# A change to a kernel

A Trainium2 kernel in raw Bass. Each change is traced through the code before it is run; then its result is given, and at the end why.

## The inputs

From the reference program:

~~~python
D_MODEL = 1024
BATCH = 1
SEQ = 512
DEPTH = 1
MIX_WIDTH = D_MODEL
ATTN_WIDTH = D_MODEL // 2
GDN_WIDTH = MIX_WIDTH - ATTN_WIDTH
DIFF_HEAD_DIM = 128
DIFF_QK_DIM = DIFF_HEAD_DIM // 2
DIFF_HEADS = ATTN_WIDTH // DIFF_HEAD_DIM
ATTN_BLOCK = 128
GDN_HEAD_DIM = 128
GDN_HEADS = GDN_WIDTH // GDN_HEAD_DIM
CONV_WIDTH = 4
GDN_CHUNK = 64
IN_COLS = 3 * ATTN_WIDTH + 4 * GDN_WIDTH + 2 * GDN_HEADS
N_KEYS = 128
N_EXPERTS = N_KEYS * N_KEYS
PEER_HEADS = 8
PEER_TOPK = 16
PEER_KEY_DIM = 256
PEER_HALF = PEER_KEY_DIM // 2
PEER_BLOCK = 128
MOD_CHUNKS = 6
NORM_EPS = 1e-6
NEG_INF = -1e30
kernel_name = "hymba_diffattn_gdn_peer_layer"
_drawn_inputs = setup_inputs
def setup_inputs(seed: int = 0) -> dict:
    key = jax.random.key(seed)
    ks = jax.random.split(key, 24)
    D = D_MODEL
    def nrm(k, shape, scale):
        return jax.random.normal(k, shape, jnp.float32) * scale
    dt = jnp.exp(jax.random.uniform(ks[10], (DEPTH, GDN_HEADS), jnp.float32,
                                    minval=math.log(1e-3), maxval=math.log(1e-1)))
    return {
        "x": nrm(ks[0], (BATCH, SEQ, D), 1.0),
        "c": nrm(ks[1], (BATCH, D), 1.0),
        "w_mod": nrm(ks[2], (DEPTH, D, MOD_CHUNKS * D), 0.5 * D ** -0.5),
        "b_mod": nrm(ks[3], (DEPTH, MOD_CHUNKS * D), 0.01),
        "pre_mix_gain": 1.0 + nrm(ks[4], (DEPTH, D), 0.02),
        "post_mix_gain": 1.0 + nrm(ks[5], (DEPTH, D), 0.02),
        "pre_ffn_gain": 1.0 + nrm(ks[6], (DEPTH, D), 0.02),
        "post_ffn_gain": 1.0 + nrm(ks[7], (DEPTH, D), 0.02),
        "w_in": nrm(ks[8], (DEPTH, D, IN_COLS), D ** -0.5),
        "conv_w": nrm(ks[9], (DEPTH, CONV_WIDTH, 3 * GDN_WIDTH), CONV_WIDTH ** -0.5),
        "a_log": jnp.log(jax.random.uniform(ks[11], (DEPTH, GDN_HEADS), jnp.float32,
                                             minval=1.0, maxval=16.0)),
        "dt_bias": dt + jnp.log(-jnp.expm1(-dt)),
        "lambda_q1": nrm(ks[12], (DEPTH, DIFF_QK_DIM), 0.1),
        "lambda_k1": nrm(ks[13], (DEPTH, DIFF_QK_DIM), 0.1),
        "lambda_q2": nrm(ks[14], (DEPTH, DIFF_QK_DIM), 0.1),
        "lambda_k2": nrm(ks[15], (DEPTH, DIFF_QK_DIM), 0.1),
        "attn_norm_gain": 1.0 + nrm(ks[16], (DEPTH, DIFF_HEAD_DIM), 0.02),
        "gdn_norm_gain": 1.0 + nrm(ks[17], (DEPTH, GDN_HEAD_DIM), 0.02),
        "w_out": nrm(ks[18], (DEPTH, MIX_WIDTH, D), MIX_WIDTH ** -0.5),
        "w_query": nrm(ks[19], (DEPTH, D, PEER_HEADS * PEER_KEY_DIM), D ** -0.5),
        "sub_keys": nrm(ks[20], (DEPTH, PEER_HEADS, 2, N_KEYS, PEER_HALF), PEER_HALF ** -0.5),
        "expert_down": nrm(ks[21], (DEPTH, N_EXPERTS, D), D ** -0.5),
        "expert_up": nrm(ks[22], (DEPTH, N_EXPERTS, D), D ** -0.5),
    }
def setup_inputs(seed=0):
    import zlib
    import numpy as np
    out = dict(_drawn_inputs(seed))
    spreads = {}
    factors = {'post_ffn_gain': 8.0, 'lambda_q2': 4.591, 'gdn_norm_gain': 3.018}
    for name, (base, spread) in spreads.items():
        noise = np.random.default_rng([zlib.crc32(name.encode()), seed]).standard_normal(out[name].shape)
        drawn = base * np.exp(spread * noise) if base else spread * noise
        out[name] = __import__('jax').numpy.asarray(drawn.astype(out[name].dtype))
    for name, factor in factors.items():
        out[name] = (out[name] * factor).astype(out[name].dtype)
    return out
~~~

## The kernel

This version passes the check below. Parts that the changes do not touch are left out, as marked.

~~~python
import math
from contextlib import ExitStack
import concourse.bass as bass
from concourse import mybir
F32 = mybir.dt.float32
F32R = mybir.dt.float32r
BF16 = mybir.dt.bfloat16
I32 = mybir.dt.int32
U32 = mybir.dt.uint32
ALU = mybir.AluOpType
ACT = mybir.ActivationFunctionType
AX_X = mybir.AxisListType.X
P = 128
D = 1024
SEQ = 512
KD = D // P
NB = SEQ // P
H = 4
HD = 128
QK = 64
CH = 64
NCH = SEQ // CH
EPS = 1e-6
NEG = -1e30
LOWEST = -3.4e38
LAMBDA_INIT = 0.8 - 0.6 * math.exp(0.0)
# ... lines 27 to 29 left out
T_VA, T_Z, T_KQ, T_GDN, T_OUT, T_QUERY = 0, 4, 8, 16, 28, 36
SLOT0 = T_KQ + 2
N_MOD = 48
# ... lines 33 to 42 left out
OH = 4
TOK4 = 4
def mod_order(m):
# ... lines 46 to 52 stand in the diff
    x1_dram = nc.dram_tensor("x1_scratch", (NB, P, D), F32).ap()
    with ExitStack() as ctx:
        def sem(name):
            return ctx.enter_context(nc.semaphore(name))
        cursor = [17408]
        def at(name, shape, dt, offset=None):
            size = 2 if dt == BF16 else 4
            for n in shape[1:]:
                size *= n
            offset = cursor[0] if offset is None else offset
            cursor[0] = offset + (size + 31) // 32 * 32
            assert cursor[0] <= 229344, (name, cursor[0])
            return nc.alloc_sbuf_tensor_at(name, shape, dt, offset=offset)
# ... lines 66 to 74 left out
        gate_m = at("gate_m", [P, D], F32)
        gate_f = at("gate_f", [P, D], F32)
# ... lines 77 to 80 left out
        act_hi = at("act_hi", [P, KD, SEQ], F32R)
        act_lo = at("act_lo", [P, KD, SEQ], F32R)
# ... lines 83 to 85 left out
        kdec = at("kdec", [P, NB, 512], F32)
        modx = at("modx", [P, 4, D], F32, phase)
        l2r = at("l2r", [P, 8, SEQ], F32, phase)
        modr = at("modr", [P, 4, D], F32)
        onat = at("onat", [P, NB, D], F32, cursor[0] - 4 * D * 4)
# ... lines 91 to 94 left out
        osq = at("osq", [P, NB * D], F32, kq)
        va = at("va", [P, NB, 512], F32)
        zs = at("zs", [P, NB, 512], F32)
        qkvT = at("qkvT", [P, 12, SEQ], F32)
# ... lines 99 to 101 left out
        TT = at("TT", [P, NB, 512], F32)
        PM = at("PM", [P, NB, 512], F32)
        after_t = cursor[0]
        bias = at("bias", [P, 2, 512], F32, t_base)
# ... lines 106 to 110 left out
        vbeta = at("vbeta", [P, NB, 512], F32, after_t)
        c_row = at("c_row", [P, D], F32, after_t + D * 4)
        masks = at("masks", [P, 10, P], F32)
        state = at("state", [P, 512], F32)
        vnew = at("vnew", [P, 512], F32)
        ones = at("ones", [P, P], F32, cursor[0] - 512 * 4)
        mrow = at("mrow", [P, 576], F32, cursor[0] + 3 * P * 4)
# ... lines 118 to 121 left out
        baT = at("baT", [8, SEQ], F32, kq + 2 * H * SEQ * 4 - SEQ * 4)
        baw_hi = at("baw_hi", [P, KD, 8], F32R, after_t + 2048)
        baw_lo = at("baw_lo", [P, KD, 8], F32R)
        xij = at("xij", [P, 2, P], I32, after_t)
        LT = at("LT", [P, NB, 512], F32, acts)
# ... lines 127 to 141 stand in the diff
        ssq = small[:, 4:8]
        rstd = small[:, 8:12]
        ssq2 = small[:, 32:40]
# ... lines 145 to 154 stand in the diff
        cursor[0] = phase
        S = at("S", [P, NB, 2 * PH, P], F32)
        stage = at("stage", [P, P, P], F32)
        keys = at("keys", [P, 2 * PH, P], F32, cursor[0] - P * P * 4)
        qTs = at("qTs", [P, 2, SEQ], F32)
        hfl2 = at("hfl2", [P, 2, SEQ], F32)
        cursor[0] = phase + (32 + 64) * 1024
# ... lines 162 to 164 left out
        cursor[0] = cand_at + OH * TOK4 * 2 * P * 4
# ... lines 166 to 182 left out
        cursor[0] = phase
# ... lines 184 to 199 left out
        s_modu = sem("mod_used")
# ... lines 201 to 213 left out
        s_silu = sem("silu_done")
# ... lines 215 to 223 left out
        s_sq = sem("qk_squares")
        s_l2 = sem("qk_norm_sums")
        s_l2r = sem("qk_norm_roots")
# ... lines 227 to 231 left out
        s_mx = sem("attn_max")
# ... lines 233 to 235 left out
        s_ptc = sem("attn_transposed_copied")
# ... lines 237 to 244 left out
        s_row = sem("gdn_decay_rows")
        s_du = sem("gdn_decay_args")
        s_de = sem("gdn_decay_exp")
        s_kg = sem("gdn_grams")
# ... lines 249 to 255 left out
        s_pp = sem("inv_P")
        s_pc = sem("inv_P_copied")
        s_tt = sem("inv_update")
# ... lines 259 to 270 stand in the diff
        s_omr = sem("head_roots")
        s_on = sem("heads_normed")
        s_oT = sem("o_transposed")
        s_ohi = sem("o_hi")
        s_olo = sem("o_lo")
# ... lines 276 to 310 left out
        def _(sp):
            dq = sp.dma_start
            dq(c_row[:], c.partition_broadcast(P)).then_inc(s_crow, 16)
            for b in range(NB):
                dq(xn[:, b, :], x[b]).then_inc(s_x, 16)
            for dst, src in [(gaincol[:], gain_cols), (modbcol[:], mod_bias_col), (baw[:], ba_w)]:
                dq(dst, src).then_inc(s_c, 16)
            def load_mod(m):
                if m >= 4:
                    sp.wait_ge(s_modu, m - 3)
                if m == 16:
                    sp.wait_ge(s_xT, KD)
                ring = modr if m < 16 else modx
                dq(ring[:, m % 4, :], mod_tiles[m]).then_inc(s_modl[m % 4], 16)
            def load_raw(n, src):
                if n >= RAW:
                    sp.wait_ge(s_lo, n - RAW + 1)
                dq(raw[:, n % RAW, :], src).then_inc(s_raw[n % RAW], 16)
            for m in range(16):
                load_mod(m)
# ... lines 331 to 337 stand in the diff
                dq(dst, src).then_inc(s_hc, 16)
            for n in range(4, T_OUT):
                load_raw(n, in_tiles[n])
                for m in range(2 * n + 8, min(2 * n + 10, N_MOD)):
# ... lines 342 to 348 stand in the diff
                load_raw(T_QUERY + n, query_tiles[n])
            sp.wait_ge(s_x1, NB)
            for b in range(NB):
                dq(x1_dram[b], xn[:, b, :]).then_inc(s_x1o, 16)
            sp.wait_ge(s_hlo, 2 * KD)
            sp.wait_ge(s_x1o, 16 * NB)
            dq(keys[:], keys_t).then_inc(s_key, 16)
# ... lines 356 to 359 left out
            def down_tiles(t0, count, gates_of=None):
                with sp.Fori(0, count // 4) as i:
                    for j in range(4):
                        t = i * 4 + (t0 + j)
                        sp.wait_ge(s_act, t + 1)
                        dq(act_dram[t], aout[:, j % 2, :]).then_inc(s_ast[j % 2], 16)
                        sp.wait_ge(s_lo, t + (T_DOWN + AHEAD - RAW + 1))
# ... lines 367 to 373 left out
            for b in range(NB):
# ... lines 375 to 378 left out
                sp.wait_ge(s_gev, RING + 32 * (b + 1))
                down_tiles(START[b] + BUILD + lead, STORE, b)
            done = START[b] + BUILD + STORE
            sp.wait_ge(s_gst, 16 * STORE * NB)
            for r in range(2):
                sp.wait_ge(s_ast[r], 16 * (done // 2))
# ... lines 385 to 405 left out
            for b in range(NB):
                sp.wait_ge(s_yo, b + 1)
                dq(out[b], yo[:, b, :]).then_inc(s_out, 16)
            sp.wait_ge(s_out, 16 * NB)
        @block.gpsimd
        def _(pool):
# ... lines 412 to 426 left out
            def lo(n, j):
                pool.wait_ge(s_hi, n + 1)
                g.tensor_tensor(wlo[:, j % SPLIT, :], raw[:, j % RAW, :],
                                whi[:, j % SPLIT, :].bitcast(F32), ALU.subtract).then_inc(s_lo, 1)
            def lows(t0, t1):
                with pool.Fori(0, (t1 - t0) // RAW) as i:
                    for j in range(RAW):
                        lo(i * RAW + (t0 + j), t0 + j)
            def lows_and_onehots(t0, b):
                with pool.Fori(0, BUILD // RAW) as i:
                    for j in range(RAW):
                        lo(i * RAW + (t0 + j), t0 + j)
                        for r in range(2):
                            slot = 2 * j + r
                            pool.wait_ge(s_oh, i * 8 + (32 * b + slot + 1))
                            tok = bass.ds(i * 32 + slot * TOK4, TOK4)
                            g.tensor_tensor(ohI[:, slot % OH * TOK4:(slot % OH + 1) * TOK4, 1, :],
# ... lines 444 to 451 stand in the diff
                lows_and_onehots(t, b)
                lows(t + BUILD, t + BUILD + REST[b])
            lows(t + BUILD + REST[b], T_ALL - 3)
# ... lines 455 to 457 left out
        def _(act):
            sc = nc.scalar
            def hi(n):
# ... lines 461 to 463 left out
                sc.copy(whi[:, n % SPLIT, :], raw[:, n % RAW, :]).then_inc(s_hi, 1)
# ... lines 465 to 467 left out
            for b in range(NB):
                sc.activation(qkvT[:, 0:2, :], xn[:, b, :].rearrange("p (a n) -> p a n", a=2),
                              ACT.Square, accum_out=ssq[:, b:b + 1]).then_inc(s_ssq, 1)
                act.wait_ge(s_ssq, b + 1)
            act.wait_ge(s_msq, 1)
            sc.activation(rstd, rstd, ACT.Sqrt).then_inc(s_rt, 1)
            act.wait_ge(s_c, 16 * 3)
            sc.copy(baw_hi[:], baw[:]).then_inc(s_bas, 1)
            act.wait_ge(s_xij, 1)
            def shifted(half, buf):
                for k in range(KD + 1):
                    if k < KD:
                        act.wait_ge(s_xT, KD * half + k + 1)
                        act.wait_ge(s_cols, k // 2 + 1 if half == 0 else 5)
                        if k >= 2:
                            act.wait_ge(s_hlo, KD * half + k - 1)
                        sc.activation(buf[:, k % 2, :], bank[(6, 0)[half] + k % 2][:], ACT.Identity,
                                      bias=bcol[:, half, k:k + 1],
                                      scale=acol[:, half, k:k + 1]).then_inc(s_hf, 1)
                    if k >= 1:
                        act.wait_ge(s_hf, KD * half + k)
# ... lines 489 to 502 left out
            def kq_copy(n):
                act.wait_ge(s_used, n + 1)
                h = (n - T_KQ) // 2
                dst, scale = (qaT, QK ** -0.5) if (n - T_KQ) % 2 else (kaT, 1.0)
                sc.mul(dst[:, h, :], bank[n % 2][:], scale).then_inc(s_kq, 1)
# ... lines 508 to 512 left out
            sc.activation(lam[:, 0:2], lam[:, 0:2], ACT.Exp).then_inc(s_lame, 1)
# ... lines 514 to 518 left out
            sc.activation(g16(G_SP), g16(G_SP), ACT.Ln, bias=1.0).then_inc(s_g1e, 1)
            def exps(i):
                act.wait_ge(s_mx, i + 1)
                n = (i % NB + 1) * P
                for m in range(2):
                    last = sc.activation(pr[:, i % 2, m, 0:n], pr[:, i % 2, m, 0:n], ACT.Exp,
                                         bias=asm[:, i % 2, 2 + m:3 + m],
                                         accum_out=asm[:, i % 2, 4 + m:5 + m])
                last.then_inc(s_ex, 1)
            def copy_t(i):
# ... lines 529 to 532 left out
                sc.copy(pT[:, i % 2, 0:n], bank[6][:, 0:n]).then_inc(s_ptc, 1)
            for s in range(T_OUT - SLOT0):
# ... lines 535 to 537 left out
                if s < H * NB:
                    exps(s)
                if 1 <= s <= H * NB:
                    copy_t(s - 1)
                if s in (10, 14):
                    g = (s - 10) // 4
# ... lines 544 to 556 stand in the diff
            for t in range(NB):
                act.wait_ge(s_du, t + 1)
                sc.activation(QKT[:, t, :], QKT[:, t, :], ACT.Exp)
                last = sc.activation(LM[:, t, :], LM[:, t, :], ACT.Exp, scale=-1.0)
                if t == NB - 1:
                    sc.activation(g16(G_EXP), g16(G_CUM), ACT.Exp)
# ... lines 563 to 568 stand in the diff
                act.wait_ge(s_LT, t + 1)
                sc.copy(LT[:, t, :], bank[4 + t % 2][:]).then_inc(s_LTc, 1)
            for k in range(1, 6):
                for t in range(NB):
                    n = (k - 1) * NB + t
                    act.wait_ge(s_pp, n + 1)
                    if k > 1:
                        act.wait_ge(s_tt, n - NB + 1)
# ... lines 577 to 594 stand in the diff
            for b in range(NB):
                for half in range(2):
                    last = sc.activation(osq[:, (2 * b + half) * 512:(2 * b + half + 1) * 512],
                                         bank[4 * half + b][:], ACT.Square,
                                         accum_out=ssq2[:, 2 * b + half:2 * b + half + 1])
# ... lines 600 to 602 left out
            sc.activation(rstd, rstd, ACT.Sqrt).then_inc(s_rt, 1)
            hi(T_QUERY)
            hi(T_QUERY + 1)
            for b in range(NB):
                act.wait_ge(s_x1, b + 1)
                last = sc.activation(osq[:, b * D:(b + 1) * D], xn[:, b, :], ACT.Square,
                                     accum_out=ssq[:, b:b + 1])
            last.then_inc(s_ssq, 1)
            act.wait_ge(s_msq, 3)
            sc.activation(rstd, rstd, ACT.Sqrt).then_inc(s_rt, 1)
            shifted(1, hfl2)
            for n in range(16):
# ... lines 615 to 617 left out
                sc.copy(qTs[:, n % 2, :], bank[n % 4][:]).then_inc(s_qT, 1)
                hi(T_QUERY + n + 2)
            def down_tiles(t0, count, b=None, first=0):
                def one(i, j, unguarded=False):
# ... lines 622 to 625 left out
                    sc.copy(whi[:, j % SPLIT, :], raw[:, slot, :]).then_inc(s_hi, 1)
# ... lines 627 to 693 left out
        def _(pe):
            mm = nc.tensor.matmul
# ... lines 696 to 746 left out
            def scores(i):
# ... lines 748 to 754 left out
                if i >= 2:
                    pe.wait_ge(s_mx, i - 1)
# ... lines 757 to 761 left out
            def transposes(i):
                pe.wait_ge(s_pd, i + 1)
                if i >= 1:
                    pe.wait_ge(s_ptc, i)
# ... lines 766 to 769 left out
            def values(i):
                h, b = divmod(i, NB)
                pe.wait_ge(s_ptc, i + 1)
                if i >= 1:
                    pe.wait_ge(s_oa, i)
                for j in range(b + 1):
# ... lines 776 to 781 stand in the diff
                if n - 2 < T_GDN:
                    pe.wait_ge(s_kq, n - 2 - T_KQ + 1)
                else:
                    pe.wait_ge(s_conv, n - 2 - T_GDN + 1)
                column_tile(n % SPLIT, bank[n % 2])
                if s < H * NB:
                    scores(s)
                if 1 <= s <= H * NB:
# ... lines 790 to 816 stand in the diff
                if t >= 2:
                    pe.wait_ge(s_L, t - 1)
                for h in range(H):
                    mm(bank[4 + t % 2][:, hs(h)], qkvT[:, 4 + h, blk(t)], qkvT[:, 4 + h, blk(t)],
                       start=True, stop=True)
                for h in range(H):
                    last = mm(bank[6 + t % 2][:, hs(h)], qkvT[:, 4 + h, blk(t)], qkvT[:, h, blk(t)],
                              start=True, stop=True)
                last.then_inc(s_kg, 1)
# ... lines 826 to 833 left out
            pe.wait_ge(s_silu, 3)
# ... lines 835 to 869 left out
            for t in range(NB):
# ... lines 871 to 881 left out
                last.then_inc(s_uw, 1)
# ... lines 883 to 890 left out
            for c in range(NCH):
                t = c // 2
                r = slice(CH * (c % 2), CH * (c % 2) + CH)
                tok = slice(c * CH, (c + 1) * CH)
                pe.wait_ge(s_st, c + 1)
                for h in range(H):
# ... lines 897 to 922 stand in the diff
                    last = nc.tensor.transpose(bank[6 + k % 2][:, blk(b)], onat[:, b, blk(k)], ident[:])
                last.then_inc(s_oT, 1)
            pe.wait_ge(s_olo, KD)
            for n in range(T_OUT, T_QUERY):
                split_wait(n)
                natural_tile(n % SPLIT, n % 4, bank[0:4] if n < T_OUT + 4 else bank[4:8])
# ... lines 929 to 989 left out
            def up_tile(t, j, start, stop):
                pe.wait_ge(s_lo, t + (T_UP + 1))
                pe.wait_ge(s_clo, t + 1)
                for b in range(NB):
                    a = blk(b)
                    for half in range(2):
                        w = slice(half * 512, (half + 1) * 512)
                        o = bank[2 * b + half][:]
                        mm(o, chi[:, j % 2, a], whi[:, j % SPLIT, w], start=start, stop=False,
                           skip_group_check=True)
                        mm(o, chi[:, j % 2, a], wlo[:, j % SPLIT, w], start=False, stop=False,
                           skip_group_check=True)
                        last = mm(o, clo[:, j % 2, a], whi[:, j % SPLIT, w], start=False, stop=stop,
                                  skip_group_check=True)
# ... lines 1004 to 1014 left out
        def _(dve):
            v = nc.vector
            tt, ts, stt = v.tensor_tensor, v.tensor_scalar, v.scalar_tensor_tensor
            def bc(ap16, t):
                return ap16[:, 4 * t:4 * t + 4].unsqueeze(2).to_broadcast([P, H, P])
# ... lines 1020 to 1082 left out
            def low(half, k, buf):
                dve.wait_ge(s_hhi, KD * half + k + 1)
                tt(act_lo[:, k, :], buf[:, k % 2, :], act_hi[:, k, :].bitcast(F32),
                   ALU.subtract).then_inc(s_hlo, 1)
# ... lines 1087 to 1097 left out
            tt(baw_lo[:], baw[:], baw_hi[:].bitcast(F32), ALU.subtract).then_inc(s_bas, 1)
            for m in range(16, 28):
                mod_tile(m)
            def conv(n):
# ... lines 1102 to 1105 left out
                for j in (2, 1, 0):
                    s = 3 - j
                    v.drain()
                    last = stt(out=o[:, s:], in0=ps[:, 0:SEQ - s], scalar=conv_w[:, n, j:j + 1],
                               in1=o[:, s:], op0=ALU.mult, op1=ALU.add)
                last.then_inc(s_conv, 1)
            dve.wait_ge(s_hc, 16 * 5)
            l64 = lam_in.rearrange("p (a n) -> p a n", a=4)
            for m in range(2):
# ... lines 1115 to 1121 stand in the diff
                mod_tile(m)
            dve.wait_ge(s_lame, 1)
            tt(lam[:, 2:3], lam[:, 0:1], lam[:, 1:2], ALU.subtract)
            v.drain()
            ts(lam[:, 2:3], lam[:, 2:3], LAMBDA_INIT, -1.0, ALU.add, ALU.mult)
# ... lines 1127 to 1158 left out
            def difference(i):
# ... lines 1160 to 1167 left out
                stt(out=pr[:, i % 2, 0, 0:n], in0=pr[:, i % 2, 1, 0:n], scalar=a[:, 1:2],
                    in1=pr[:, i % 2, 0, 0:n], op0=ALU.mult, op1=ALU.add).then_inc(s_pd, 1)
            def attn_out(i):
                h, b = divmod(i, NB)
                dve.wait_ge(s_av, i + 1)
                v.tensor_copy(onat[:, b, h * HD:(h + 1) * HD],
                              bank[7][:, 0:HD]).then_inc(s_oa, 1)
# ... lines 1175 to 1189 left out
            v.tensor_copy(gB[:], g16(G_LOG).unsqueeze(2).to_broadcast([P, 16, P])).then_inc(s_gB, 1)
            dve.wait_ge(s_gc, 1)
            v.tensor_copy(g16(G_CUM), bank[7][:, 0:16]).then_inc(s_gcc, 1)
            v.memset(state[:], 0.0).then_inc(s_st, 1)
            v.drain()
# ... lines 1195 to 1221 stand in the diff
                tt(by_head(LM[:, t, :]), by_head(LM[:, t, :]), bc(g16(G_BETA), t),
                   ALU.mult).then_inc(s_L, 1)
                v.drain()
                tt(by_head(PM[:, t, :]), by_head(LM[:, t, :]), mask4(M_FIRST), ALU.mult)
                v.drain()
                tt(by_head(Tm[:, t, :]), ident[:].unsqueeze(1).to_broadcast([P, H, P]),
                   by_head(PM[:, t, :]), ALU.subtract)
            tt(g16(G_BEXP), g16(G_BETA), g16(G_EXP), ALU.mult)
            v.drain()
            for t in range(NB):
# ... lines 1232 to 1234 left out
                tt(by_head(TT[:, t, :]), ident[:].unsqueeze(1).to_broadcast([P, H, P]),
                   by_head(PM[:, t, :]), ALU.subtract).then_inc(s_td, 1)
# ... lines 1237 to 1242 left out
            def masked(n):
# ... lines 1244 to 1246 left out
                tt(by_head(LM[:, t, :]), by_head(LT[:, t, :]), mask4(MT + 1 + k), ALU.mult).then_inc(s_lm, 1)
            def updated(n):
# ... lines 1249 to 1252 left out
                tt(TT[:, t, :], TT[:, t, :], bank[4 + t % 2][:], ALU.subtract).then_inc(s_td, 1)
# ... lines 1254 to 1256 left out
                scaled_vk(t)
            for n in range(5 * NB):
                updated(n)
# ... lines 1260 to 1310 stand in the diff
            ts(rstd, rstd, 1.0 / D, EPS, ALU.mult, ALU.add).then_inc(s_msq, 1)
            inverse_root(2)
            dve.wait_ge(s_xr, 16 * NB)
            for b in range(NB):
                for half in range(2):
                    w = slice(half * 512, (half + 1) * 512)
                    stt(out=xs2[:, b, w], in0=bank[4 * half + b][:], scalar=rstd[:, b:b + 1],
                        in1=gate_m[:, w], op0=ALU.mult, op1=ALU.mult)
                v.drain()
                tt(xn[:, b, :], xn[:, b, :], xs2[:, b, :], ALU.add).then_inc(s_x1, 1)
            dve.wait_ge(s_ssq, NB + 2)
            ts(rstd, ssq, 1.0 / D, EPS, ALU.mult, ALU.add).then_inc(s_msq, 1)
# ... lines 1323 to 1349 left out
            def staged(q0, tok):
                dve.wait_ge(s_glo, q0 + 2)
                for s in range(2):
                    for u2 in range(2):
                        ps = bank[4 + 2 * s + u2][:].rearrange("p (t c i) -> p t c i", t=2, c=2)
                        first = tok + (s * TOK4 + u2 * 2)
# ... lines 1356 to 1359 left out
            def retrieve(b):
# ... lines 1361 to 1386 left out
                for m, (op, arg) in enumerate([(ALU.logical_shift_right, 4), (ALU.bitwise_and, 15)]):
# ... lines 1388 to 1394 left out
                    half = topf[:].rearrange("p (h c) k -> p h c k", c=2)[:, :, m, :]
# ... lines 1396 to 1413 left out
            def onehots(b):
                def one(i, r, free):
                    if free:
                        staged(i * OH + (32 * b + r - OH), i * (OH * TOK4) + (r - OH) * TOK4)
                    def spread(row, s):
                        tok = bass.ds(i * (OH * TOK4) + (r + s) * TOK4, TOK4)
# ... lines 1420 to 1469 left out
            for b in range(NB):
# ... lines 1471 to 1475 left out
                tt(yo[:, b, :], yo[:, b, :], x1[:, b, :], ALU.add).then_inc(s_yo, 1)
def kernel(**inputs):
# ... lines 1478 to 1497 left out
    arrays = {
# ... lines 1499 to 1502 left out
        "gain_cols": np.concatenate([a["pre_mix_gain"], a["pre_ffn_gain"], a["post_mix_gain"],
                                     a["post_ffn_gain"]]).reshape(4, KD, P).transpose(2, 0, 1),
        "in_tiles": np.concatenate([natural_tiles(va), natural_tiles(z),
                                    np.stack([column_tiles(ka), column_tiles(qa)], 1).reshape(8, P, D),
                                    column_tiles(qkv)]),
        "ba_w": ba.reshape(KD, P, 2 * H).transpose(1, 0, 2),
        "conv_col": a["conv_w"][0].reshape(4, 12, P).transpose(2, 1, 0).reshape(P, 48),
# ... lines 1510 to 1516 stand in the diff
        "expert_tiles": np.concatenate([down, up]),
    }
    nc = bacc.Bacc("TRN2", target_bir_lowering=False, num_devices=1)
    feed, args = {}, []
    for name, v in arrays.items():
        v = np.ascontiguousarray(v)
# ... lines 1523 to 1528 left out
~~~

## The check

Each version is built for the chip and then run in the instruction-level simulator with its race detector on. The run must end, and the outputs must be finite and agree with the reference within bounds. A version can fail by a data race, a semaphore race, a deadlock, NaN or inf, wrong values, a read of memory that it has not written, or a refusal by the build. The simulator fills memory that was never written with NaN and refuses most reads of bytes that still belong to an earlier tile. The race detector takes semaphore waits and drains, with what follows from them, as order. Queue order serves between TensorE's matmuls and transposes, except in the row-tile case below; on another engine it does not order a compute instruction's write after an earlier compute instruction's read, whatever the distance. It also counts as data races, when nothing orders them, two engines on one PSUM bank and 32-partition quadrant, reads included; two matmuls from different row tiles of one tiling mode into one bank and quadrant; and two Pool instructions in which different Q7 cores both read or both write the same 16 partitions, the cores being counted from each operand's start partition. A wait on an engine's compute instruction covers its earlier compute instructions. Most reads of SBUF or PSUM bytes last written under another tensor's name are refused, padding included.

## Change 1, to the kernel above

~~~diff
--- before.py
+++ after.py
@@ -46,7 +46,7 @@
     half, r = divmod(m, 24)
     return (3 * half + r % 2, r // 2) if r < 16 else (3 * half + 2, r - 16)
 def build(nc, x, c, mod_tiles, mod_bias_col, gain_cols, in_tiles,
-          ba_w, conv_col, a_log, dt_bias, lambdas, head_gains, out_tiles, query_tiles, keys_t,
+          ba_w, conv_col, a_log, dt_bias, lambdas, head_gain_cols, out_tiles, query_tiles, keys_t,
           expert_tiles, out):
     act_dram = nc.dram_tensor("act_scratch", (N_TILES, P, SEQ), F32).ap()
     gate_dram = nc.dram_tensor("gate_scratch", (N_TILES, P, SEQ), F32).ap()
@@ -127,15 +127,16 @@
         LM = at("LM", [P, NB, 512], F32)
         QKT = at("QKT", [P, NB, 512], F32)
         wT = at("wT", [P, NB, 512], F32)
+        egT = at("egT", [P, NB, 512], F32, cursor[0] - NB * 512 * 4)
         gB = at("gB", [P, 16, P], F32, cursor[0] - NB * 512 * 4)
+        carried = vbeta[:, 0, :]
         M_INCL, M_STRICT, M_U, M_FIRST, MT = 0, 1, 2, 3, 4
         def mask4(m):
             return masks[:, m, :].unsqueeze(1).to_broadcast([P, H, P])
         def by_head(ap):
             return ap.rearrange("p (h n) -> p h n", h=H)
         conv_w = mrow[:, 0:48].rearrange("p (n j) -> p n j", n=12)
-        again = mrow[:, 48:176]
-        ggain = mrow[:, 176:304]
+        hgain = mrow[:, 48:50]
         lam_in = mrow[:, 304:560]
         lam = mrow[:, 560:564]
         eps_t = small[:, 0:1]
@@ -145,10 +146,13 @@
         asm = small[:, 40:52].rearrange("p (s v) -> p s v", s=2)
         mark = small[:, 56:57]
         G_BETA, G_Y, G_AY, G_SP, G_CUM, G_EXP, G_DEC, G_BEXP, G_LOG = range(9)
+        SUM_BANK = [2, 3, 4, 5, 6, 4, 5, 6]
         def g16(i):
             return gsm[:, 16 * i:16 * i + 16]
         g_last = gsm[:, 144:176]
         o_ms = gsm[:, 176:208]
+        def heads(g0):
+            return o_ms.rearrange("p (b g) -> p b g", b=NB)[:, :, g0:g0 + 4]
         alog4 = gsm[:, 208:212]
         dt4 = gsm[:, 212:216]
         bank = [ctx.enter_context(nc.psum_tensor(f"bank{i}", [P, 512], F32)) for i in range(8)]
@@ -259,12 +263,21 @@
         s_td = sem("inv_T_ready")
         s_uw = sem("gdn_uw")
         s_uwc = sem("gdn_uw_copied")
-        s_st0 = sem("scan_state_cleared")
+        s_arg = sem("gdn_decay_differences")
+        s_mk = sem("gdn_decays_masked")
+        s_qg = sem("q_decayed")
+        s_car = sem("scan_state_decayed")
+        s_osq = sem("gdn_head_squares")
+        s_asq = sem("attn_head_squares")
+        s_ams = sem("attn_mean_squares")
+        s_amr = sem("attn_head_roots")
+        s_amd = sem("attn_inverse_roots")
+        s_ona = sem("attn_heads_normed")
         s_wS = sem("scan_wS")
         s_qS = sem("scan_qS")
         s_vn = sem("scan_vnew")
         s_kv = sem("scan_kv")
-        s_qkv = sem("scan_qkv")
+        s_qkv = sem("scan_outputs")
         s_st = sem("scan_state")
         s_oc = sem("scan_out_copied")
         s_oms = sem("head_mean_squares")
@@ -331,7 +344,7 @@
                 if m in (5, 7, 9, 11):
                     load_raw((m - 5) // 2, in_tiles[(m - 5) // 2])
             for dst, src in [(mrow[:, 0:48], conv_col),
-                             (mrow[:, 48:304], head_gains.partition_broadcast(P)),
+                             (hgain, head_gain_cols),
                              (alog4, a_log.partition_broadcast(P)),
                              (dt4, dt_bias.partition_broadcast(P)),
                              (lam_in, lambdas.partition_broadcast(P))]:
@@ -342,7 +355,7 @@
                     load_mod(m)
             for n in range(8):
                 load_raw(T_OUT + n, out_tiles[n])
-            sp.wait_ge(s_on, 1)
+            sp.wait_ge(s_on, NB)
             for b in range(NB):
                 dq(xn[:, b, :], x[b]).then_inc(s_xr, 16)
             for n in range(4):
@@ -444,8 +457,42 @@
                                             ohE(b, slot % OH),
                                             pickT[:, 3, tok].unsqueeze(2).to_broadcast([P, TOK4, P]),
                                             ALU.mult).then_inc(s_ohl, 1)
+            def by_head(ap):
+                return ap.rearrange("p (h n) -> p h n", h=H)
+            lows(0, T_OUT)
+            for t in range(NB):
+                pool.wait_ge(s_arg, t + 1)
+                g.tensor_tensor(by_head(LM[:, t, :]), by_head(QKT[:, t, :]), mask4(M_INCL), ALU.mult)
+                g.drain()
+                g.tensor_tensor(by_head(QKT[:, t, :]), by_head(QKT[:, t, :]), mask4(M_U),
+                                ALU.mult).then_inc(s_du, 1)
+            for t in range(NB):
+                pool.wait_ge(s_de, t + 1)
+                g.tensor_tensor(by_head(LM[:, t, :]), by_head(LM[:, t, :]), mask4(M_STRICT),
+                                ALU.mult).then_inc(s_mk, 1)
+                g.tensor_tensor(by_head(QKT[:, t, :]), by_head(QKT[:, t, :]), mask4(M_U),
+                                ALU.mult).then_inc(s_mk, 1)
+            pool.wait_ge(s_kg, NB)
+            pool.wait_ge(s_de, NB + 1)
+            for t in range(NB):
+                q = qkvT[:, 0:H, t * P:(t + 1) * P]
+                last = g.tensor_tensor(q, q, by_head(egT[:, t, :]), ALU.mult)
+            last.then_inc(s_qg, 1)
+            pool.wait_ge(s_uw, NB)
+            for c in range(NCH - 1):
+                pool.wait_ge(s_st, c + 1)
+                g.tensor_tensor(by_head(carried), by_head(state[:]),
+                                g_last[:, 4 * c:4 * c + 4].unsqueeze(2).to_broadcast([P, H, P]),
+                                ALU.mult).then_inc(s_car, 1)
+                if c >= 3:
+                    b = c - 3
+                    if b == 0:
+                        pool.wait_ge(s_amd, 1)
+                    o = by_head(onat[:, b, 0:512])
+                    g.tensor_tensor(o, o, o_ms[:, 8 * b:8 * b + 4].unsqueeze(2).to_broadcast([P, H, P]),
+                                    ALU.mult).then_inc(s_ona, 1)
             first = T_DOWN + LEAD
-            lows(0, first)
+            lows(T_OUT, first)
             lo(first, first)
             for b in range(NB):
                 t = T_DOWN + START[b] + 1
@@ -544,13 +591,14 @@
                     act.wait_ge(s_conv, 4 * g + 4)
                     sc.activation(qkvT[:, 4 * g:4 * g + 4, :], qkvT[:, 4 * g:4 * g + 4, :],
                                   ACT.Silu).then_inc(s_silu, 1)
-            act.wait_ge(s_modu, N_MOD)
-            act.wait_ge(s_silu, 2)
-            for n in range(8):
-                sc.activation(l2r[:, n, :], qkvT[:, n, :], ACT.Square).then_inc(s_sq, 1)
+                    if g == 0:
+                        act.wait_ge(s_modu, N_MOD)
+                    act.wait_ge(s_silu, g + 1)
+                    for n in range(4 * g, 4 * g + 4):
+                        sc.activation(l2r[:, n, :], qkvT[:, n, :], ACT.Square).then_inc(s_sq, 1)
             for n in range(8):
                 act.wait_ge(s_l2, n + 1)
-                sc.activation(l2r[:, n, :], bank[4 + n % 3][:], ACT.Ln, bias=eps_t).then_inc(s_l2r, 1)
+                sc.activation(l2r[:, n, :], bank[SUM_BANK[n]][:], ACT.Ln, bias=eps_t).then_inc(s_l2r, 1)
             for n in range(8):
                 act.wait_ge(s_l2r, n + 1)
                 sc.activation(l2r[:, n, :], l2r[:, n, :], ACT.Exp, scale=-0.5).then_inc(s_l2e, 1)
@@ -563,6 +611,10 @@
                     sc.activation(g16(G_DEC), g16(G_DEC), ACT.Exp)
                     last = sc.activation(g_last, g_last, ACT.Exp)
                 last.then_inc(s_de, 1)
+            act.wait_ge(s_row, NB)
+            for t in range(NB):
+                last = sc.activation(egT[:, t, :], bank[t][:], ACT.Exp)
+            last.then_inc(s_de, 1)
             act.wait_ge(s_conv, 12)
             sc.activation(qkvT[:, 8:12, :], qkvT[:, 8:12, :], ACT.Silu).then_inc(s_silu, 1)
             for t in range(NB):
@@ -577,18 +629,48 @@
                     sc.copy(PM[:, t, :], bank[t % 2][:]).then_inc(s_pc, 1)
             for t in range(NB):
                 act.wait_ge(s_uw, t + 1)
+                if t == 0:
+                    act.wait_ge(s_qg, 1)
                 sc.copy(u[:, t, :], bank[2 * (t % 2)][:])
                 sc.copy(wT[:, t, :], bank[2 * (t % 2) + 1][:]).then_inc(s_uwc, 1)
-            for g, dst in enumerate((gate_m, gate_f)):
+            def gate_copy(g):
                 act.wait_ge(s_gsp, g + 1)
                 for half in range(2):
-                    last = sc.copy(dst[:, half * 512:(half + 1) * 512], bank[6 + half][:])
+                    last = sc.copy((gate_m, gate_f)[g][:, half * 512:(half + 1) * 512], bank[6 + half][:])
                 last.then_inc(s_gate, 1)
-            act.wait_ge(s_oms, 1)
-            sc.activation(o_ms, o_ms, ACT.Sqrt).then_inc(s_omr, 1)
+            def head_squares(b, g0):
+                for g in range(g0, g0 + H):
+                    last = sc.activation(TT[:, b, (g % H) * HD:(g % H + 1) * HD],
+                                         onat[:, b, g * HD:(g + 1) * HD], ACT.Square,
+                                         accum_out=o_ms[:, 8 * b + g:8 * b + g + 1])
+                return last
+            gate_copy(0)
+            for b in range(NB):
+                last = head_squares(b, 0)
+            last.then_inc(s_asq, 1)
+            sc.drain()
+            for c in range(NCH):
+                t = c // 2
+                r = slice(CH * (c % 2), CH * (c % 2) + CH)
+                act.wait_ge(s_qkv, c + 1)
+                sc.copy(onat[r, t, 512:1024], bank[2 + c % 2][r, :]).then_inc(s_oc, 1)
+                if c == 0:
+                    gate_copy(1)
+                if c % 2:
+                    act.wait_ge(s_oc, c + 1)
+                    head_squares(t, H).then_inc(s_osq, 1)
+                if c == 1:
+                    act.wait_ge(s_ams, 1)
+                    sc.activation(heads(0), heads(0), ACT.Sqrt).then_inc(s_amr, 1)
+                if c >= 2 and c % 2 == 0 or c == NCH - 1:
+                    n = t if c == NCH - 1 else t - 1
+                    act.wait_ge(s_oms, n + 1)
+                    rows = o_ms[:, 8 * n + 4:8 * n + 8]
+                    sc.activation(rows, rows, ACT.Sqrt).then_inc(s_omr, 1)
             for k in range(KD):
                 act.wait_ge(s_oT, k + 1)
-                sc.copy(act_hi[:, k, :], bank[6 + k % 2][:]).then_inc(s_ohi, 1)
+                g = hgain[:, k // 4:k // 4 + 1]
+                sc.activation(act_hi[:, k, :], bank[6 + k % 2][:], ACT.Identity, scale=g).then_inc(s_ohi, 1)
             for n in range(T_OUT + 2, T_QUERY):
                 hi(n)
             act.wait_ge(s_used, T_QUERY)
@@ -776,6 +858,15 @@
                     last = mm(bank[7][:, 0:HD], pT[:, i % 2, j * P:(j + 1) * P],
                               va[:, j, h * HD:(h + 1) * HD], start=(j == 0), stop=(j == b))
                 last.then_inc(s_av, 1)
+            def norm_sums(n):
+                pe.wait_ge(s_sq, n + 1)
+                if n < 4:
+                    pe.wait_ge(s_mx, 15 + n // 2)
+                elif n == 4:
+                    pe.wait_ge(s_ptc, H * NB)
+                else:
+                    pe.wait_ge(s_l2r, n - 2)
+                mm(bank[SUM_BANK[n]][:], ones[:], l2r[:, n, :], start=True, stop=True).then_inc(s_l2, 1)
             for s in range(T_OUT - SLOT0):
                 n = SLOT0 + s
                 split_wait(n)
@@ -790,27 +881,25 @@
                     transposes(s - 1)
                 if 2 <= s <= H * NB + 1:
                     values(s - 2)
+                if s == H * NB + 1:
+                    for n2 in range(4):
+                        norm_sums(n2)
             def blk(t):
                 return slice(t * P, (t + 1) * P)
             def hs(h):
                 return slice(h * HD, (h + 1) * HD)
-            def norm_sums(n):
-                pe.wait_ge(s_sq, n + 1)
-                if n >= 3:
-                    pe.wait_ge(s_l2r, n - 2)
-                mm(bank[4 + n % 3][:], ones[:], l2r[:, n, :], start=True, stop=True).then_inc(s_l2, 1)
-            for n in range(3):
+            for n in range(4, 7):
                 norm_sums(n)
             pe.wait_ge(s_oa, H * NB)
             pe.wait_ge(s_gB, 1)
             mm(bank[7][:, 0:16], masks[:, M_U, :], g16(G_LOG), start=True, stop=True).then_inc(s_gc, 1)
             pe.wait_ge(s_conv, 12)
+            pe.wait_ge(s_l2r, 2)
             for t in range(NB):
                 for h in range(H):
                     last = mm(bank[t][:, hs(h)], gB[:, 4 * t + h, :], masks[:, M_U, :], start=True, stop=True)
                 last.then_inc(s_row, 1)
-            for n in range(3, 8):
-                norm_sums(n)
+            norm_sums(7)
             pe.wait_ge(s_l2n, 8)
             pe.wait_ge(s_gcc, 1)
             for t in range(NB):
@@ -897,26 +986,32 @@
                     off = h * HD + CH * (c % 2)
                     last = mm(bank[0][r, hs(h)], wT[:, t, off:off + CH], state[:, hs(h)], start=True, stop=True)
                 last.then_inc(s_wS, 1)
+                if c == 0:
+                    pe.wait_ge(s_qg, 1)
                 if c >= 2:
                     pe.wait_ge(s_oc, c - 1)
                 for h in range(H):
-                    last = mm(bank[2 + c % 2][r, hs(h)], qkvT[:, h, tok], state[:, hs(h)], start=True, stop=True)
-                last.then_inc(s_qS, 1)
+                    mm(bank[2 + c % 2][r, hs(h)], qkvT[:, h, tok], state[:, hs(h)], start=(h == 0),
+                       stop=False, skip_group_check=True)
                 pe.wait_ge(s_vn, c + 1)
-                for h in range(H):
-                    last = mm(bank[1][:, hs(h)], kdec[r, t, hs(h)], vnew[r, hs(h)], start=True, stop=True)
-                last.then_inc(s_kv, 1)
+                if c < NCH - 1:
+                    for h in range(H):
+                        last = mm(bank[1][:, hs(h)], kdec[r, t, hs(h)], vnew[r, hs(h)], start=True, stop=True)
+                    last.then_inc(s_kv, 1)
                 for h in range(H):
                     off = h * HD + CH * (c % 2)
-                    last = mm(bank[4 + c % 2][r, hs(h)], QKT[r, t, off:off + CH], vnew[r, hs(h)],
-                              start=True, stop=True)
+                    last = mm(bank[2 + c % 2][r, hs(h)], QKT[r, t, off:off + CH], vnew[r, hs(h)],
+                              start=False, stop=True, skip_group_check=True)
                 last.then_inc(s_qkv, 1)
                 if c == 0:
                     pe.wait_ge(s_gate, 1)
                     gate_row(1)
             pe.wait_ge(s_gate, 2)
-            pe.wait_ge(s_on, 1)
             for k in range(KD):
+                if k == 0:
+                    pe.wait_ge(s_ona, NB)
+                if k == 4:
+                    pe.wait_ge(s_on, NB)
                 if k >= 2:
                     pe.wait_ge(s_olo, k - 1)
                 for b in range(NB):
@@ -1115,7 +1210,7 @@
                 tt(l64[:, m, :], l64[:, m, :], l64[:, 2 + m, :], ALU.mult)
             v.drain()
             v.tensor_reduce(lam[:, 0:2], l64[:, 0:2, :], AX_X, ALU.add).then_inc(s_lam, 1)
-            ts(again, again, 1.0 - LAMBDA_INIT, None, ALU.mult)
+            ts(hgain[:, 0:1], hgain[:, 0:1], 1.0 - LAMBDA_INIT, None, ALU.mult)
             dve.wait_ge(s_baT, 1)
             v.tensor_copy(baT[:], bank[2][0:8, :]).then_inc(s_bac, 1)
             for m in range(28, 36):
@@ -1195,27 +1290,20 @@
             for t in range(NB):
                 dve.wait_ge(s_row, t + 1)
                 row = by_head(bank[t][:])
-                tt(by_head(QKT[:, t, :]), row, bc(g16(G_CUM), t), ALU.subtract)
                 for s in range(2):
                     r = slice(CH * s, CH * (s + 1))
                     tt(g16(G_DEC)[r, 4 * t:4 * t + 4], row[r, :, CH * s + CH - 1],
                        g16(G_CUM)[r, 4 * t:4 * t + 4], ALU.subtract)
                     c = 2 * t + s
                     v.tensor_copy(g_last[:, 4 * c:4 * c + 4], row[:, :, CH * s + CH - 1])
-                v.drain()
-                tt(by_head(LM[:, t, :]), by_head(QKT[:, t, :]), mask4(M_INCL), ALU.mult)
-                v.drain()
-                tt(by_head(QKT[:, t, :]), by_head(QKT[:, t, :]), mask4(M_U), ALU.mult).then_inc(s_du, 1)
+                tt(by_head(QKT[:, t, :]), row, bc(g16(G_CUM), t), ALU.subtract).then_inc(s_arg, 1)
             for n in range(8):
                 dve.wait_ge(s_l2e, n + 1)
                 stt(out=qkvT[:, n, :], in0=qkvT[:, n, :], scalar=HD ** -0.5 if n < 4 else 1.0,
                     in1=l2r[:, n, :], op0=ALU.mult, op1=ALU.mult).then_inc(s_l2n, 1)
             for t in range(NB):
-                dve.wait_ge(s_de, t + 1)
-                tt(by_head(LM[:, t, :]), by_head(LM[:, t, :]), mask4(M_STRICT), ALU.mult)
-                tt(by_head(QKT[:, t, :]), by_head(QKT[:, t, :]), mask4(M_U), ALU.mult)
-                v.drain()
                 dve.wait_ge(s_kg, t + 1)
+                dve.wait_ge(s_mk, 2 * t + 2)
                 tt(LM[:, t, :], LM[:, t, :], bank[4 + t % 2][:], ALU.mult)
                 tt(QKT[:, t, :], QKT[:, t, :], bank[6 + t % 2][:], ALU.mult)
                 v.drain()
@@ -1260,51 +1348,45 @@
                 if n + NB < 5 * NB:
                     v.drain()
                     masked(n + NB)
-            def chunk_out(c):
-                t = c // 2
-                r = slice(CH * (c % 2), CH * (c % 2) + CH)
-                o = onat[r, t, 512:1024]
-                dve.wait_ge(s_qkv, c + 1)
-                tt(by_head(o), by_head(bank[2 + c % 2][r, :]),
-                   g16(G_EXP)[r, 4 * t:4 * t + 4].unsqueeze(2).to_broadcast([CH, H, P]), ALU.mult)
-                v.drain()
-                tt(o, o, bank[4 + c % 2][r, :], ALU.add).then_inc(s_oc, 1)
+            def mean_squares(t):
+                dve.wait_ge(s_osq, t + 1)
+                rows = o_ms[:, 8 * t + 4:8 * t + 8]
+                ts(rows, rows, 1.0 / HD, EPS, ALU.mult, ALU.add).then_inc(s_oms, 1)
+            def normed_heads(t):
+                dve.wait_ge(s_omr, t + 1)
+                rows = o_ms[:, 8 * t + 4:8 * t + 8]
+                o = onat[:, t, 512:1024]
+                v.reciprocal(rows, rows)
+                tt(o, o, zs[:, t, :], ALU.mult)
+                v.drain()
+                tt(by_head(o), by_head(o), rows.unsqueeze(2).to_broadcast([P, H, P]),
+                   ALU.mult).then_inc(s_on, 1)
             dve.wait_ge(s_uwc, NB)
             for c in range(NCH):
                 t = c // 2
                 r = slice(CH * (c % 2), CH * (c % 2) + CH)
                 dve.wait_ge(s_wS, c + 1)
                 tt(vnew[r, :], u[r, t, :], bank[0][r, :], ALU.subtract).then_inc(s_vn, 1)
-                dve.wait_ge(s_qS, c + 1)
-                tt(by_head(state[:]), by_head(state[:]),
-                   g_last[:, 4 * c:4 * c + 4].unsqueeze(2).to_broadcast([P, H, P]), ALU.mult)
-                v.drain()
-                dve.wait_ge(s_kv, c + 1)
-                tt(state[:], state[:], bank[1][:], ALU.add).then_inc(s_st, 1)
-                chunk_out(c)
-            v.drain()
-            of = onat[:].rearrange("p b n -> p (b n)")
-            o32 = of.rearrange("p (m n) -> p m n", n=HD)
-            tt(osq[:], of, of, ALU.mult)
-            v.drain()
-            v.tensor_reduce(o_ms, osq[:].rearrange("p (m n) -> p m n", n=HD), AX_X, ALU.add)
-            v.drain()
-            ts(o_ms, o_ms, 1.0 / HD, EPS, ALU.mult, ALU.add).then_inc(s_oms, 1)
-            dve.wait_ge(s_omr, 1)
-            v.reciprocal(o_ms, o_ms)
-            v.drain()
-            tt(o32, o32, o_ms.unsqueeze(2).to_broadcast([P, 32, HD]), ALU.mult)
-            v.drain()
-            o4 = onat[:].rearrange("p b (m n) -> p b m n", n=HD)
-            for b in range(NB):
-                tt(o4[:, b, 0:4, :], o4[:, b, 0:4, :], again.unsqueeze(1).to_broadcast([P, 4, HD]), ALU.mult)
-                tt(o4[:, b, 4:8, :], o4[:, b, 4:8, :], ggain.unsqueeze(1).to_broadcast([P, 4, HD]), ALU.mult)
-            v.drain()
-            tt(onat[:, :, 512:1024], onat[:, :, 512:1024], zs[:], ALU.mult).then_inc(s_on, 1)
+                if c == 1:
+                    dve.wait_ge(s_asq, 1)
+                    ts(heads(0), heads(0), 1.0 / HD, EPS, ALU.mult, ALU.add).then_inc(s_ams, 1)
+                if c == 2:
+                    dve.wait_ge(s_amr, 1)
+                    v.reciprocal(heads(0), heads(0)).then_inc(s_amd, 1)
+                if c >= 2 and c % 2 == 0:
+                    mean_squares(t - 1)
+                if c < NCH - 1:
+                    dve.wait_ge(s_car, c + 1)
+                    dve.wait_ge(s_kv, c + 1)
+                    tt(state[:], carried, bank[1][:], ALU.add).then_inc(s_st, 1)
+                if c >= 2 and c % 2 == 0:
+                    normed_heads(t - 1)
+            mean_squares(NB - 1)
+            normed_heads(NB - 1)
             for k in range(KD):
                 dve.wait_ge(s_ohi, k + 1)
-                tt(act_lo[:, k, :], bank[6 + k % 2][:], act_hi[:, k, :].bitcast(F32),
-                   ALU.subtract).then_inc(s_olo, 1)
+                stt(out=act_lo[:, k, :], in0=bank[6 + k % 2][:], scalar=hgain[:, k // 4:k // 4 + 1],
+                    in1=act_hi[:, k, :].bitcast(F32), op0=ALU.mult, op1=ALU.subtract).then_inc(s_olo, 1)
             dve.wait_ge(s_ssq, NB + 1)
             v.tensor_reduce(rstd, ssq2.rearrange("p (b a) -> p b a", a=2), AX_X, ALU.add)
             v.drain()
@@ -1510,7 +1592,7 @@
         "a_log": a["a_log"][0],
         "dt_bias": a["dt_bias"][0],
         "lambdas": np.concatenate([a[f"lambda_{n}"][0] for n in ("q1", "q2", "k1", "k2")]),
-        "head_gains": np.concatenate([a["attn_norm_gain"][0], a["gdn_norm_gain"][0]]),
+        "head_gain_cols": np.stack([a["attn_norm_gain"][0], a["gdn_norm_gain"][0]], 1),
         "out_tiles": natural_tiles(a["w_out"][0]),
         "query_tiles": column_tiles(a["w_query"][0]),
         "keys_t": a["sub_keys"][0].reshape(2 * PH, P, P).transpose(2, 0, 1),
~~~

### Trace

1. Hunks in order.
- `head_gain_cols` replaces `head_gains`. `hgain = mrow[:, 48:50]` is loaded by the same fourth DMA on `s_hc`.
- `egT` is placed on the bytes of `wT`/`gB`, and `carried = vbeta[:, 0, :]`. `SUM_BANK`, `heads()` and new semaphores are added.
- SP waits `s_on` NB.
- Pool takes over the masks, the q decay, the state decay and the attention-head scaling, between `lows(0, T_OUT)` and `lows(T_OUT, first)`.
- ACT: squares move into slots 10 and 14; `egT` exp from banks 0-3; head squares, output copies and roots in the scan; gain applied in `act_hi`.
- PE: `norm_sums` moves partly to slot 17; q·S and QKT·vnew accumulate in bank 2 + c%2.
- DVE: row loop, scan and head norm are rewritten; `act_lo` uses `stt`.

2. Pool loop counts. `slot = 2 * j + r` with `tok = i * 32 + slot * TOK4` gives 8 slots per trip, so RAW = 4. `lows(0, 28)` makes 7 trips. `lows(T_OUT, first)` makes (first-28)/4, whole exactly when the old first/4 was. Does parking Pool before lo(28) starve anyone? `load_raw(31)` needs `s_lo` 28, which is met. `load_raw(32)` needs 29, so SP stalls, but after the rest of the out tiles SP's next work already waits for `s_on`. The next split tile, 28, is used by PE after the transposes. Closed.

3. ACT at slot 10 waits `s_modu` 48 before squaring into `l2r`, which covers `modx`. Can that deadlock? SP loads m = 46, 47 at n = 19, after `load_raw(19)`, which needs `s_lo` 16. Tile 19 has already been convolved by the `s_conv` 4 wait, so SP is not the obstacle. DVE's calls for m = 36..47 lie in lines left out. If they were all after the slots this would hang; if they are spread over the early slots it does not. The printed lines do not decide this. The loads go two per input tile, so m = 47 is issued with tile 19, which fits the early slots. It remains a residual risk.

4. `norm_sums` banks 2,3,4,5,6,4,5,6. `scores(i)` waits `s_mx` i-1, so a score pair is free after its own maximum. n = 0,1 wait `s_mx` 15 (i = 14), n = 2,3 wait 16 (i = 15). n = 4 (bank 6) waits `s_ptc` 16, ACT's last copy. n = 5 waits `s_l2r` 3, which is n = 2's Ln on bank 4; n = 6 waits 4; n = 7 waits 5 (bank 6). The row matmuls on banks 2 and 3 wait `s_l2r` 2. Squares 0-3 are made at ACT slot 10 and PE asks at slot 17, so no cycle. The writer of `ones` is left out; PE's DVE waits by slot 17 are later than any setup write.

5. Row decays. DVE reads bank t, then its last `tt` raises `s_arg`. Pool writes LM, drains, and rewrites QKT in place with `s_du`. ACT exps after `s_du` t+1. Is ACT's `egT` read of banks 0-3 a collision with DVE's reads? ACT has by then waited `s_du` NB, after `s_arg` NB, after every DVE row read. Closed. PE's next use of banks 0-3 follows `s_silu` 3 or the inverse, and `s_silu` 3 is raised by ACT after the `egT` reads. `egT` overwrites `gB` after `s_row` NB, when PE has read it.

6. Pool masks after `s_de` t+1, two `s_mk` per t; DVE waits 2t+2 (2, 4, 6, 8), both done. G_EXP, G_DEC and g_last are finished by `s_de` NB, reached by DVE through `s_mk` 8.

7. q decay. Pool waits `s_kg` NB, so the grams have read undecayed q, and `s_de` NB+1 = 5 for `egT`. In `egT`, column j holds the cumulative decay of token j on every partition, matching q's [feature, token] layout. ACT writes `wT` over `egT` only after `s_qg`; PE waits `s_qg` before q·S. Closed.

8. Scan accumulation. At c = 0, h = 0 starts on bank 2, partitions 0-63, and clears the bits of the whole bank on those two quadrants. h = 1..3 have `start=False` on clear bits and overwrite; the QKT products then add. The Trainium skill's PSUM page gives exactly this idiom, with disjoint columns. c = 1 uses bank 3, partitions 64-127. Is the 128-row product followed by a 64-row product a row-tile hazard? They are different tiling modes, and the 128-row product occupies every row group, so they are not two separate row tiles; bank 2 always sees rows 0-63 and bank 3 rows 64-127. Bank reuse at c waits `s_oc` c-1, so c = 2 needs chunk 0 copied, and c = 7 needs 6 copies.

9. The `s_qS` wait is gone: who protects `state` from DVE's overwrite? DVE waits `s_kv` c+1, issued by PE after q·S. Pool's read is covered by `s_car` c+1. `carried`, written at c by Pool after `s_st` c+1, is after DVE's read in c-1. Its first write follows `s_uw` NB, the last read of `vbeta`. `s_st` reaches 1+7 = 8, which PE needs at c = 7. For c = 7 kv, car and state are all skipped together. `vnew[r]` at c is rewritten after `s_wS` c+1, later than c-2's products.

10. ACT/DVE interleave. c = 0: ACT gate_copy(1) waits `s_gsp` 2, which PE raises after `s_qkv` 1 and `s_gate` 1; gate_copy(0) came earlier. c = 1: `s_asq`, then DVE `s_ams`; ACT copies chunk 1, squares heads of t = 0, then roots. c = 2: DVE needs `s_amr` and `s_osq` 1, both from ACT at c = 1. normed_heads(0) needs `s_omr` 1, from ACT at c = 2 after `s_qkv` 3; PE has that after `s_vn` 3, raised earlier in the same trip. c = 4 and 6 repeat for n = 1, 2. c = 7: n = 3 needs `s_oms` 4, issued by DVE after its loop on `s_osq` 4. No cycle.

11. Bytes. The dumps into `TT` are written twice by ACT, with `sc.drain()` between, and start after `s_uw` NB. `heads(0)` touches columns 8b..8b+3, while ACT squares write 8t+4..8t+7: disjoint. onat's upper half is squared after `s_oc` c+1, so both 64-row halves are in. DVE rescales after `s_osq`, with a drain before the second multiply; `rows` from the reciprocal is behind the same drain. Pool scales onat b = 0..3 at c = 3..6 after `s_amd`; PE waits `s_ona` 4 for k < 4 and `s_on` 4 for k = 4.

12. Gains. After the transpose the partition is the feature, and k//4 picks attention or GDN. `hgain[:, 0:1]` holds the 1 - LAMBDA_INIT factor from DVE. `act_hi` rounds bank·g, and `act_lo` is bank·g minus that with a single PSUM input. `act_lo` overlies QKT and `wT`, whose last PE reads precede `s_oT`. Values agree. `s_on` 4 for SP follows the scan, and Pool's leftover scaling touches only onat and o_ms.

13. No fault is established. The riskiest new access is the shared accumulation in bank 2 + c%2, closed by `start=(h == 0)` and `pe.wait_ge(s_oc, c - 1)`. The unseen mod schedule of step 3 is the main doubt. The forecast is a pass.

Verdict before the run: it passes the check (chance of passing: 80 in 100).

### Result

The version passed the check.

## Why change 1 passed

A near version failed with a data race:

~~~text
RaceCondition: Single-core race (core 0)
WRITE(wT_106) without proper synchronization with prior op READ(egT_107) which is Pool instruction #59, but this WRITE is only synchronized with Pool instructions through #58.
Prior Instruction I-1707 :  PL TensorTensor wait:S[gdn_decay_exp]>=5 out=[dt.float32@qkvT_77_set:[[6144, 128], [512, 4], [1, 128]]] in=[dt.float32@qkvT_77_set:[[6144, 128], [512, 4], [1, 128]], dt.float32@egT_107_set:[[2048, 128], [1, 512]]] op=AluOpType.mult 
Current Instruction I-2740 : ACT TensorCopy out=[dt.float32@wT_106_set:[[2048, 128], [1, 512]]] in=[dt.float32@bank1_set:[[512, 128], [1, 512]]]  update:S[gdn_uw_copied]++1
~~~

From that version to this one:

~~~diff
--- before.py
+++ after.py
@@ -630,4 +630,6 @@
             for t in range(NB):
                 act.wait_ge(s_uw, t + 1)
+                if t == 0:
+                    act.wait_ge(s_qg, 1)
                 sc.copy(u[:, t, :], bank[2 * (t % 2)][:])
                 sc.copy(wT[:, t, :], bank[2 * (t % 2) + 1][:]).then_inc(s_uwc, 1)
@@ -669,5 +671,5 @@
                 act.wait_ge(s_oT, k + 1)
                 g = hgain[:, k // 4:k // 4 + 1]
-                sc.activation(act_hi[:, k, :], bank[6 + k % 2][:], ACT.Copy, scale=g).then_inc(s_ohi, 1)
+                sc.activation(act_hi[:, k, :], bank[6 + k % 2][:], ACT.Identity, scale=g).then_inc(s_ohi, 1)
             for n in range(T_OUT + 2, T_QUERY):
                 hi(n)
@@ -990,6 +992,6 @@
                     pe.wait_ge(s_oc, c - 1)
                 for h in range(H):
-                    mm(bank[2 + c % 2][r, hs(h)], qkvT[:, h, tok], state[:, hs(h)], start=True, stop=False,
-                       skip_group_check=True)
+                    mm(bank[2 + c % 2][r, hs(h)], qkvT[:, h, tok], state[:, hs(h)], start=(h == 0),
+                       stop=False, skip_group_check=True)
                 pe.wait_ge(s_vn, c + 1)
                 if c < NCH - 1:
~~~

The likeliest break is the reuse of one byte range by `egT` and `wT`. Change 1 places `egT` at `cursor[0] - NB * 512 * 4`, right after `wT`, so both names cover the same bytes. Pool reads `egT` in `g.tensor_tensor(q, q, by_head(egT[:, t, :]), ALU.mult)`; ACT later writes `wT` with `sc.copy(wT[:, t, :], bank[2 * (t % 2) + 1][:])`. The wait `act.wait_ge(s_uw, t + 1)` is on PE and is not shown to carry Pool's progress through these products.

What keeps it right is `if t == 0:` / `act.wait_ge(s_qg, 1)`. `s_qg` is raised on the last of Pool's four products, and a wait on an engine's compute instruction covers its earlier compute instructions.

The near version lacks those two lines. Its message names exactly this pair: ACT's I-2740 writing `wT_106` against Pool's I-1707 reading `egT_107`, with ACT synchronized only through Pool instruction #58, one short of #59. The rule comes from the check and the message: a write over bytes another engine reads needs a wait covering that read.

The near version also differs in `start=True` on every head and in `ACT.Copy`. The message concerns neither; the run stopped at the race, so their effect is not run.

On a chip. No chip run of this version is shown, and a pass in the simulator leaves that open.

The trace in hindsight. The forecast was right. Step 7 decided it: "ACT writes `wT` over `egT` only after `s_qg`", the very wait the near version lacks. Step 1 is false in one detail: `hgain` is loaded by the second of the five DMAs on `s_hc`, not the fourth. Nothing rests on it, since DVE waits for all five with `dve.wait_ge(s_hc, 16 * 5)`. Step 13 ranks the bank 2 + c%2 accumulation as riskiest; the near version's reported fault was step 7's pair. Step 3 rested on left-out `mod_tile` lines, and the pass settles that doubt for the simulator: no deadlock. Steps 4 and 5 also lean on left-out lines, for `ones` and the later users of banks 0-3.

To carry over. When a change lays a new tensor over another's bytes and gives its reads to a different engine, check that the next writer of those bytes is behind a wait that covers the last such read.
